# A change to a kernel

A Trainium2 kernel in Tile. Each change is traced through the code before it is run; then its result is given, and at the end why.

## The inputs

From the reference program:

~~~python
D_MODEL = 1024
BATCH = 1
SEQ = 256
DEPTH = 2
GRID_W = 64
CTX_LEN = 256
HEAD_DIM = 64
A_Q_HEADS = 8
A_KV_HEADS = 2
B_HEADS = 4
B_KEY_DIM = 128
B_VAL_DIM = 128
HGRN_CHUNK = 32
C_HEADS = 16
NA_ROWS = 8
NA_COLS = 16
D_FF = 2816
CONV_W = 3
ROPE_THETA = 10000.0
Q_BLOCK = 128
EPS = 1e-6
ATTN_SCALE = HEAD_DIM ** -0.5
HGRN_SCALE = B_KEY_DIM ** -0.5
N_EVEN = (DEPTH + 1) // 2
N_ODD = DEPTH // 2
A_Q_W = A_Q_HEADS * HEAD_DIM
A_KV_W = A_KV_HEADS * HEAD_DIM
B_K_W = B_HEADS * B_KEY_DIM
B_V_W = B_HEADS * B_VAL_DIM
EVEN_IN_W = A_Q_W + 2 * A_KV_W + 3 * B_K_W + 2 * B_V_W
EVEN_SPLITS = (A_Q_W, A_Q_W + A_KV_W, A_Q_W + 2 * A_KV_W, A_Q_W + 2 * A_KV_W + B_K_W,
               A_Q_W + 2 * A_KV_W + 2 * B_K_W, A_Q_W + 2 * A_KV_W + 3 * B_K_W,
               A_Q_W + 2 * A_KV_W + 3 * B_K_W + B_V_W)
EVEN_OUT_W = A_Q_W + B_V_W
C_W = C_HEADS * HEAD_DIM
MOBA_HEAD_DIM = 128
MOBA_HEADS = D_MODEL // (2 * MOBA_HEAD_DIM)
MOBA_BLOCK = 256
MOBA_TOPK = 3
GLA_DV = 128
def setup_inputs(seed=0):
    out = dict(first_inputs(seed))
    for name, value in second_inputs(seed + 1).items():
        if name != "x":
            out[name + "_2"] = value
    return out
def setup_inputs(seed=0):
    import zlib
    import numpy as np
    out = dict(_drawn_inputs(seed))
    spreads = {}
    factors = {'even_q_norm': 3.833,
     'even_k_norm': 3.525,
     'odd_rpb': 4.573,
     'ffn_conv_b': 2.834,
     'rpe_bias_2': 3.447,
     'ev_gk_b_2': 8.0,
     'ev_norm_2': 27.238,
     'od_a_log_2': 3.941,
     'od_norm_2': 31.352}
    for name, (base, spread) in spreads.items():
        noise = np.random.default_rng([zlib.crc32(name.encode()), seed]).standard_normal(out[name].shape)
        drawn = base * np.exp(spread * noise) if base else spread * noise
        out[name] = __import__('jax').numpy.asarray(drawn.astype(out[name].dtype))
    for name, factor in factors.items():
        out[name] = (out[name] * factor).astype(out[name].dtype)
    return out
~~~

## The kernel

This version passes the check below. Parts that the changes do not touch are left out, as marked.

~~~python
import math
from contextlib import ExitStack
from itertools import chain, islice
from types import SimpleNamespace
import numpy as np
import concourse.bass as bass
import concourse.tile as tile
from concourse import mybir
F32 = mybir.dt.float32
F32R = mybir.dt.float32r
BF = mybir.dt.bfloat16
I32 = mybir.dt.int32
# ... lines 13 to 17 left out
P = 128
D = 1024
KC = 8
# ... lines 21 to 24 left out
SPLIT = ("w_in", "w_out", "up", "down", "qkv", "w_out1", "ev", "ev_out", "od", "od_out")
# ... lines 26 to 34 left out
    at = 0
# ... lines 36 to 59 left out
    same = (i // 64) == (j // 64)
# ... lines 61 to 105 left out
    live = list(gens)
# ... lines 107 to 114 left out
def drain(g):
    for _ in g:
        pass
class K:
# ... lines 119 to 133 left out
    def pool(self, name, st, bufs=1):
# ... lines 135 to 165 left out
        self.items, self.issued, self.used, self.live, self.turnto, self.ready = items, 0, 0, {}, 0, None
    def _issue(self):
        key, parts = self.items[self.issued]
        pool = self.ringp
        if self.more and key[0] in ("sh_gu", "sh_d", "gu", "d"):
# ... lines 171 to 176 left out
        self.live[self.issued] = (key, t)
# ... lines 178 to 185 left out
    def weights(self, key):
        self.prefetch()
        k, t = self.live.pop(self.used)
        assert k == key, (k, key)
        self.used += 1
        return t
# ... lines 192 to 201 left out
    def parts(self, key):
        n = 1024 if key[0] == "down" and key[-1] + 4 > FC else 2048
        t = self.weights(key)[:, :n]
# ... lines 205 to 218 left out
    def feat_items(self, key, W, cols):
        return [((key, c0), [self.kmajor(W, 0, KC, c0, 256)]) for c0 in cols]
# ... lines 221 to 232 left out
    def mods(self, l, vecs, wp, bufs, lent=0):
# ... lines 234 to 309 left out
    def after(self, more=None, lag=2):
# ... lines 311 to 318 left out
    def lin_feat(self, w, hT, t0, ntok, f0, evac, kc=KC):
# ... lines 320 to 327 left out
    def lin_tok(self, w, hT, t0, evac, n, kc=KC):
# ... lines 329 to 366 left out
    def feed(self, work, xs, hT, segs):
        n = len(xs) * P
        for k in range(KC):
# ... lines 370 to 373 left out
            for tiles, sc, sh in segs:
                a, b = tiles[0] * P, (tiles[-1] + 1) * P
                self.affine(tmp[:, a:b], ps[:, a:b], sc[:, k:k + 1], sh[:, k:k + 1])
# ... lines 377 to 426 left out
    def moe_items(self, l):
# ... lines 428 to 435 left out
        it = [(("sh_gu", l, h), [
# ... lines 437 to 455 left out
    def second_block(self, st):
# ... lines 457 to 461 left out
        for l in (2, 3):
            if l in self.phases and (l, 0) not in self.modc:
                with ExitStack() as s1:
                    drain(self.mods(l, (0, 1, 2, 4, 3, 5), self.pool("modp", s1), 3))
# ... lines 466 to 519 left out
    def modulation(self, pool, l, i_sc, i_sh, key, kl):
        nc = self.nc
        sc, sh = self.need(self.modc, l, i_sc)[:, 0], self.need(self.modc, l, i_sh)[:, 0]
        a = pool.tile([P, 8], F32, name=self.name("A"))
        if key is None:
            nc.vector.tensor_scalar(a, sc, 1.0, None, op0=OP.add)
            return a, sh
# ... lines 527 to 530 left out
        nc.vector.tensor_add(b, b, sh)
# ... lines 532 to 547 left out
    def layer2(self, yh):
        with ExitStack() as st:
            yT = self.two(yh, [P, KC, T], "yT2", tag="yh", bufs=2)
# ... lines 551 to 555 left out
    def mix_and_moe(self, st, yh, op, l, mix):
        self.more, self.turnto = self.pool("more", st, NMORE), NRING - 1
        drain(mix)
# ... lines 559 to 561 left out
    def moba_gla(self, st, yT, mix):
# ... lines 563 to 580 left out
        wglr = hp.tile([P, KC, P], F32, name="wglr")
        nc.gpsimd.memset(wglr, 0.0)
        nc.gpsimd.dma_start(wglr[:, :, :16], A["ev_w_in_2"][0][:, 3072:3088].rearrange("(c p) f -> p c f", p=P))
        wg = self.two(hp, [P, KC, P], "wglr")
# ... lines 585 to 588 left out
        hT = self.two(hp, [P, KC, T], "hT2")
# ... lines 590 to 644 left out
        drain(aside)
# ... lines 646 to 712 left out
            out[t] = aw.tile([P, 2, 2, P], F32, name=self.name("at"))
# ... lines 714 to 717 left out
    def gla_out(self, aw, got, qe, eb, V, gate, yT):
        nc, kt, S = self.nc, got["kt"], {}
        rest = []
        def state(n):
            t, r = n // 2, (n % 2) * 64
            pu = self.bank()
            for c in range(2):
                for par in range(2):
                    nc.tensor.matmul(pu[par * 64:(par + 1) * 64, c * P:(c + 1) * P],
# ... lines 727 to 729 left out
            if n == 0:
                nc.vector.tensor_copy(s.rearrange("p a b -> p (a b)"), pu[:, :256])
            else:
                for c in range(2):
                    nc.vector.scalar_tensor_tensor(s[:, c], S[n][:, c], eb[:, c, n * 64 + 63:n * 64 + 64], pu[:, c * P:(c + 1) * P],
# ... lines 735 to 754 left out
            for par in range(2):
                p3 = po[par][:, :256].rearrange("p (h d) -> p h d", h=2)
                nc.scalar.activation(sq[:, par::2], p3, AF.Square)
                nc.vector.tensor_tensor(o[:, par::2], p3, gate[:, t].rearrange("p (h d) -> p h d", d=P)[:, par::2], op=OP.mult)
            ss = aw.tile([P, 4], F32, name=self.name("ss"), tag="gss", bufs=2)
            nc.vector.tensor_reduce(ss, sq, axis=AX.X, op=OP.add)
            rs = aw.tile([P, 4], F32, name=self.name("rs"), tag="grs", bufs=2)
            self.rsqrt(aw, rs, ss, 4, 1.0 / 128, 1e-6)
            nc.vector.tensor_tensor(o, o, rs[:, :, None].to_broadcast([P, 4, P]), op=OP.mult)
            rest.append(o)
            yield
        for t, o in enumerate(rest):
            pt = self.bank()
            for k in range(4):
                self.transpose(pt[:, k * P:(k + 1) * P], o[:, k])
            self.turn([a[:, 4:8, t * P:(t + 1) * P] for a in yT], pt.rearrange("p (k q) -> p k q", k=4))
            yield
    def moe(self, st, yh, op, l):
        nc, A, tc = self.nc, self.A, self.tc
        mp = self.pool("moe", st)
        m = SimpleNamespace(l=l)
        tc.keep_in_program_order(nc.scalar.activation(self.scrap, self.mhalf[:, 0:1], AF.Sigmoid))
        m.M = mp.tile([P, 2, 64], F32, name="M")
        m.Wt = mp.tile([P, 2, 64], F32, name="Wt")
        m.pos = mp.tile([P, 2, 64], F32, name="pos")
        m.WH = mp.tile([P, 2, 64], F32R, name="WH")
        m.WL = mp.tile([P, 2, 64], F32R, name="WL")
        m.posT = mp.tile([64, T], BF, name="posT")
        m.identb = mp.tile([64, 64], BF, name="identb")
        nc.vector.tensor_copy(m.identb, self.c("ident")[:64, :64])
        m.lists = mp.tile([1, 64], I32, name="lists")
        m.pw = mp.tile([64, 2, T], F32, name="pw")
        m.Es = mp.tile([64, 3, 32], F32, name="Es")
        m.ones = mp.tile([P, P], F32, name="ones")
        nc.gpsimd.memset(m.ones, 1.0)
        dp = st.enter_context(tc.tile_pool(name=self.name("dram"), bufs=1, space=bass.MemoryType.DRAM))
        m.pd = dp.tile([64, 2, T], F32, name=self.name("pd"))
        m.bd = dp.tile([1, 32], F32, name=self.name("bd"))
        m.G = self.mod_row(op, l + 2, 5, tag="G", bufs=1)
        m.a8, m.b8 = self.mod_cols(mp, l + 2, 4), self.mod_cols(mp, l + 2, 3)
        sts = [mp.tile([P, 16], F32, name=self.name("st")) for _ in range(2)]
        m.acc = [[self.bank() for _ in range(2)] for _ in range(2)]
        m.gp = self.pool("gat", st)
        with ExitStack() as s1:
            rp = self.pool("route", s1)
            hT = rp.tile([P, KC, T], F32, name="hTm")
            rw = rp.tile([P, KC, 64], F32, name="rw")
            nc.gpsimd.dma_start(rw, A["moe_router_w_2"][l].rearrange("(c p) f -> p c f", p=P))
            rb = self.row_bcast(rp, A["moe_router_b_2"][l], 64)
            a, b = self.modulation(rp, l + 2, 4, 3, "ln_mix", l)
            pts = [self.bank() for _ in range(4)]
            for t in range(2):
                for k in range(KC):
                    self.transpose(pts[k // 2][:, (k % 2 * 2 + t) * P:(k % 2 * 2 + t + 1) * P], self.z[t][:, k * P:(k + 1) * P])
            for k in range(KC):
                i = self.affine(hT[:, k], pts[k // 2][:, k % 2 * T:(k % 2 + 1) * T], a[:, k:k + 1], b[:, k:k + 1], "av"[k % 2])
                if k == KC - 2:
                    last = i.ins
            m.hT = hT
            self.route(rp, m, rw, rb, hT)
            m.zH, m.zL = self.two(yh, [P, 2, KC, P], "zt", tag="yh", bufs=2)
            with tc.issue_after(last), tc.issue_after(i.ins):
                for t in range(2):
                    self.split(m.zH[:, t], m.zL[:, t], self.z[t].rearrange("p (q c) -> p c q", c=KC))
            with tc.issue_after(self.lnpow):
                self.finish(rp, A["ln_mix_g_2"][l], A["ln_mix_b_2"][l])
        with ExitStack() as s1:
            wk = self.pool("ex", s1)
            self.experts(wk, m)
            for t in range(2):
                for c in range(2):
                    nc.vector.bn_stats(sts[t][:, c * 6:(c + 1) * 6], m.acc[t][c])
                i = self.norm_rest(self.z[t], sts[t], m.acc[t], t)
                if t == 0:
                    self.hold = i.ins
    def mod_cols(self, pool, l, i):
        t = pool.tile([P, KC], F32, name=self.name("mc"))
        d = self.need(self.modr, l, i)
        self.nc.gpsimd.dma_start(t, bass.AP(tensor=d.tensor, offset=d.offset, ap=[[512, 4], [8, 32], [1, 8]]))
        return t
# ... lines 835 to 845 stand in the diff
        for t in range(2):
            sg, hb = self.act_tiles(m)
            nc.scalar.activation(sg, pu[t][:, :256], AF.Silu)
            nc.vector.tensor_mul(hb.rearrange("p c q -> p (c q)"), sg, pu[t][:, 256:])
            m.shT.append(self.turned(m, hb))
    def act_tiles(self, m):
        return (m.gp.tile([P, 256], F32, name=self.name("sg"), tag="sg", bufs=1),
                m.gp.tile([P, 2, P], F32, name=self.name("hb"), tag="hb", bufs=1))
    def turned(self, m, hb):
        ps = self.bank()
        for c in range(2):
            self.transpose(ps[:, c * P:(c + 1) * P], hb[:, c])
        hbT = m.gp.tile([P, 2, P], F32, name=self.name("hbT"), tag="hbT", bufs=3)
        self.evac(hbT.rearrange("p c s -> p (c s)"), ps[:, :256], "a")
        return hbT
    def shared_down(self, m):
        nc = self.nc
        w = self.weights(("sh_d", m.l)).rearrange("p (c f) -> p c f", f=D)
        with self.tc.issue_after(self.lnpow):
            nc.gpsimd.tensor_tensor(w, w, m.G[:, None, :].to_broadcast([P, 2, D]), op=OP.mult)
        for t in range(2):
            for n in range(2):
                s = slice(n * 512, (n + 1) * 512)
                nc.tensor.matmul(m.acc[t][n], self.c("alpha"), self.x[t][:, s], start=True, stop=False, skip_group_check=True)
                for c in range(2):
                    nc.tensor.matmul(m.acc[t][n], m.shT[t][:, c], w[:, c, s], start=False, stop=False, skip_group_check=True)
    def route(self, rp, m, rw, rb, hT):
        nc = self.nc
        SENT, MARK = -3e38, -2e30
        def tile_(name, n):
            return rp.tile([P, 2, n], F32, name=self.name(name))
        s, sel, g8, gs, top, gm, top6, mk, sm = (tile_(n, w) for n, w in (
            ("s", 64), ("sel", 72), ("g8", 64), ("gs", 16), ("top", 8), ("gm", 16), ("top6", 8), ("mk", 72), ("sm", 2)))
        nc.vector.memset(sel[:, :, 64:], SENT)
        nc.vector.memset(gs[:, :, 8:], SENT)
        ps = [self.bank() for _ in range(2)]
        for t in range(2):
            for k in range(KC):
                i = nc.tensor.matmul(ps[t][:, :64], hT[:, k, t * P:(t + 1) * P], rw[:, k], start=(k == 0), stop=(k == KC - 1))
            nc.scalar.activation(s[:, t], ps[t][:, :64], AF.Sigmoid)
        m.sh = self.shared(m)
        with self.tc.issue_after(i.ins):
            early = next(m.sh)
        nc.vector.tensor_tensor(sel[:, :, :64], s, rb[:, None, :].to_broadcast([P, 2, 64]), op=OP.add)
        for t in range(2):
            for g in range(8):
                nc.vector.max(g8[:, t, g * 8:(g + 1) * 8], sel[:, t, g * 8:(g + 1) * 8])
        nc.vector.tensor_add(gs[:, :, :8], g8[:, :, 0::8], g8[:, :, 1::8])
        for t in range(2):
            nc.vector.max(top[:, t], gs[:, t, :8])
        nc.vector.memset(top[:, :, 4:], SENT)
        for t in range(2):
            nc.vector.match_replace(gm[:, t], in_to_replace=top[:, t], in_values=gs[:, t], imm_value=MARK)
        nc.vector.tensor_scalar(gm[:, :, :8], gm[:, :, :8], MARK, 1e30, op0=OP.is_equal, op1=OP.mult)
        nc.vector.tensor_scalar(gm[:, :, :8], gm[:, :, :8], 1e30, None, op0=OP.subtract)
        for t in range(2):
            s3 = sel[:, t, :64].rearrange("p (g e) -> p g e", e=8)
            nc.vector.tensor_tensor(s3, s3, gm[:, t, :8, None].to_broadcast([P, 8, 8]), op=OP.add)
            nc.vector.max(top6[:, t], sel[:, t, :64])
        nc.vector.memset(top6[:, :, 6:], SENT)
        for t in range(2):
            nc.vector.match_replace(mk[:, t], in_to_replace=top6[:, t], in_values=sel[:, t], imm_value=MARK)
        nc.vector.tensor_scalar(m.M, mk[:, :, :64], MARK, None, op0=OP.is_equal)
        ps = self.bank()
        with self.tc.issue_after(early):
            nc.tensor.matmul(ps[:, :128], self.c("upto"), m.M.rearrange("p t e -> p (t e)"), start=True, stop=False, skip_group_check=True)
        nc.tensor.matmul(ps[:, 64:128], m.ones, m.M[:, 0], start=False, stop=True, skip_group_check=True)
        nc.vector.tensor_tensor(m.pos.rearrange("p t e -> p (t e)"), ps[:, :128], m.M.rearrange("p t e -> p (t e)"), op=OP.mult)
        nc.vector.tensor_mul(m.Wt, s, m.M)
        nc.vector.tensor_reduce(sm[:, :, 0], m.Wt, axis=AX.X, op=OP.add)
        nc.vector.tensor_scalar(sm[:, :, 0], sm[:, :, 0], 1e-20, None, op0=OP.add)
        nc.vector.reciprocal(sm[:, :, 1], sm[:, :, 0])
        for t in range(2):
            nc.vector.tensor_scalar(m.Wt[:, t], m.Wt[:, t], sm[:, t, 1:2], 2.5, op0=OP.mult, op1=OP.mult)
        nc.vector.tensor_copy(m.WH, m.Wt)
        nc.vector.tensor_sub(m.WL, m.Wt, m.WH.bitcast(F32))
    def by_expert(self, m):
        nc, gp, pw, Es = self.nc, m.gp, m.pw, m.Es
        pt = self.bank()
        for t in range(2):
# ... lines 926 to 940 left out
        nc.tensor.matmul(pc[:64, 0:1], self.c("before")[:64, :64], nb[:, 3:4], start=True, stop=True)
# ... lines 942 to 958 left out
        nc.vector.tensor_copy(m.lists[:, 0:32], pc[0:1, 0:32])
        nc.vector.tensor_copy(m.lists[:, 32:33], nf)
        bf = gp.tile([1, 32], F32, name=self.name("bf"))
        nc.vector.tensor_scalar(bf, pc[0:1, 64:96], 1025.0, None, op0=OP.add)
        nc.scalar.dma_start(m.bd, bf)
        self.vreg[m.l] = [nc.sync.value_load(m.lists[0:1, i:i + 1], min_val=0, max_val=63) for i in range(2)]
        yield
    def rows(self, m, O):
        nc = self.nc
        y = m.gp.tile([P, D], F32, name=self.name("yg"), tag="yg", bufs=1)
        x = m.gp.tile([P, D], F32, name=self.name("xg"), tag="xg", bufs=2).rearrange("p (k s) -> p k s", k=KC)
        for g in range(2):
            ps = self.bank()
            n = 0
            for t in range(2):
                for hp in (m.zH, m.zL):
                    nc.tensor.matmul(ps, O[:, t], hp[:, t, g * 4:g * 4 + 4].rearrange("p c q -> p (c q)"), start=(n == 0), stop=(n == 3))
                    n += 1
            self.evac(y[:, g * 512:(g + 1) * 512], ps, "av"[g])
        def after():
            for g in range(2):
                ps = self.bank()
                for k in range(g * 4, g * 4 + 4):
                    self.transpose(ps[:, k % 4 * P:(k % 4 + 1) * P], y[:, k * P:(k + 1) * P])
                for k in range(g * 4, g * 4 + 4):
                    self.affine(x[:, k], ps[:, k % 4 * P:(k % 4 + 1) * P], m.a8[:, k:k + 1], m.b8[:, k:k + 1], "av"[g])
        return x, after
    def experts(self, wk, m):
        nc, l, acc = self.nc, m.l, m.acc
        st = {}
        def turned(dt):
            return m.gp.tile([P, T], dt, name=self.name("OT"), tag="OT", bufs=3)
        def gather(p):
            e = p[0]
            ws = m.gp.tile([P, 2], F32, name=self.name("ws"), tag="ws", bufs=2)
            O = m.gp.tile([P, 2, P], F32R, name=self.name("OH"), tag="OH", bufs=3)
            if e == "v0":
                ps = self.bank()
                for i in range(2):
                    h = slice(i * 64, (i + 1) * 64)
                    nc.tensor.matmul(ps[h, :T], m.Es[:, 0, i:i + 1].to_broadcast([64, 64]), m.pw[:, 0], start=True, stop=True)
                    nc.tensor.matmul(ps[h, T:], m.Es[:, 0, i:i + 1].to_broadcast([64, 64]), m.pw[:, 1], start=True, stop=True)
                pb = self.bank()
                for i in range(2):
                    nc.tensor.matmul(pb[i * 64:(i + 1) * 64, :2], m.Es[:, 1, i:i + 1].to_broadcast([64, 64]), m.Es[:, 2, 0:2],
                                     start=True, stop=True)
                nc.vector.scalar_tensor_tensor(ws[:, 1:2], pb[:, 0:1], 1024.0, self.c("slot"), op0=OP.add, op1=OP.add)
                OF = turned(F32)
                nc.vector.tensor_scalar(OF, ps[:, :T], ws[:, 1:2], None, op0=OP.is_equal)
                OT = turned(F32R)
                nc.vector.tensor_copy(OT, OF)
                pt = self.bank()
                for t in range(2):
                    self.transpose(pt[:, t * P:(t + 1) * P], OF[:, t * P:(t + 1) * P])
                nc.vector.tensor_copy(O.rearrange("p t s -> p (t s)"), pt[:, :T])
                nc.vector.tensor_mul(OF, OF, ps[:, T:])
                nc.vector.tensor_reduce(ws[:, 0:1], OF, axis=AX.X, op=OP.add)
                x, after = self.rows(m, O)
                st[e] = (x, ws, OT)
                return after
            nc.vector.tensor_tensor(O.rearrange("p t (e s) -> p t e s", e=2), self.c("iota")[:, None, None, :].to_broadcast([P, 2, 2, 64]),
                                    m.pos[:, :, e:e + 2, None].to_broadcast([P, 2, 2, 64]), op=OP.is_equal)
            x, after = self.rows(m, O)
            OT = turned(F32R)
            st[e] = (x, ws, OT)
            def rest():
                after()
                ps = self.bank()
                n = 0
                for t in range(2):
                    for W in (m.WH, m.WL):
                        nc.tensor.matmul(ps[:, T:T + 2], O[:, t], W[:, t, e:e + 2], start=(n == 0), stop=(n == 3))
                        n += 1
                for i in range(2):
                    nc.vector.tensor_copy(ws[i * 64:(i + 1) * 64, 0:1], ps[i * 64:(i + 1) * 64, T + i:T + i + 1])
                if e:
                    back(e, OT, ps)
            return rest
        def back(e, OT, ps):
            for i in range(2):
                nc.tensor.matmul(ps[i * 64:(i + 1) * 64, :T], m.identb[:, e + i:e + i + 1].to_broadcast([64, 64]), m.posT,
                                 start=True, stop=True)
            nc.vector.tensor_scalar(OT, ps[:, :T], self.c("slot"), None, op0=OP.is_equal)
        def up(p):
            x, ws, OT = st[p[0]]
            ps = self.bank()
            for k in range(KC):
                if k % 4 == 0:
                    w = [self.weights(("gu", l, e, k // 4)).rearrange("p (w c f) -> p w c f", w=2, f=256) for e in p]
                for i in range(2):
                    nc.tensor.matmul(ps[i * 64:(i + 1) * 64], x[:, k, i * 64:(i + 1) * 64], w[i][:, :, k % 4, :],
                                     start=(k == 0), stop=(k == KC - 1))
            sg, hb = self.act_tiles(m)
            nc.scalar.activation(sg, ps[:, :256], AF.Silu)
            nc.vector.scalar_tensor_tensor(hb.rearrange("p c q -> p q c"), sg.rearrange("p (q c) -> p q c", c=2), ws[:, 0:1],
                                           ps[:, 256:].rearrange("p (q c) -> p q c", c=2), op0=OP.mult, op1=OP.mult)
            return hb
        def down(p, hbT):
            w = [self.weights(("d", l, e)).rearrange("p (c f) -> p c f", f=D) for e in p]
            y = m.gp.tile([P, D], F32, name=self.name("yg"), tag="yg", bufs=1)
            yH = wk.tile([P, D], F32R, name=self.name("yH"), tag="yH", bufs=2)
            yL = wk.tile([P, D], F32R, name=self.name("yL"), tag="yL", bufs=2)
            for n in range(2):
                s = slice(n * 512, (n + 1) * 512)
                ps = self.bank()
                for c in range(2):
                    for i in range(2):
                        nc.tensor.matmul(ps[i * 64:(i + 1) * 64], hbT[:, c, i * 64:(i + 1) * 64], w[i][:, c, s],
                                         start=(c == 0), stop=(c == 1))
                nc.vector.tensor_mul(y[:, s], ps, m.G[:, s])
                self.split(yH[:, s], yL[:, s], y[:, s])
            st[p[0]] = (yH, yL, st[p[0]][2])
        def combine(p):
            yH, yL, OT = st.pop(p[0])
            for t in range(2):
                for y in (yH, yL):
                    for n in range(2):
                        nc.tensor.matmul(acc[t][n], OT[:, t * P:(t + 1) * P], y[:, n * 512:(n + 1) * 512],
                                         start=False, stop=y is yL, skip_group_check=True)
# ... lines 1078 to 1087 stand in the diff
            if j:
                combine(seq[j - 1])
            else:
                self.shared_down(m)
            hbT = self.turned(m, hb)
            if rest:
                rest()
            down(p, hbT)
        combine(seq[-1])
        self.overflow(wk, m)
    def overflow(self, wk, m):
        nc, A, tc, l, acc = self.nc, self.A, self.tc, m.l, m.acc
        ds = bass.ds
        n = nc.values_load(m.lists[0:1, 32:33], min_val=0, max_val=30)
        g, u, d = A["moe_w_gate_2"][l], A["moe_w_up_2"][l], A["moe_w_down_2"][l]
        def quad(tag, dt=F32):
            return (wk if tag in ("yH", "yL") else m.gp).tile([P, D], dt, name=self.name("q"), tag=tag, bufs=1 if tag == "yg" else 2)
        with tc.For_i(0, n, 1) as it:
            e = nc.sync.value_load(m.lists[0:1, ds(it + 2, 1)], min_val=0, max_val=63)
            prow = wk.tile([P, 2, T], F32, name=self.name("prow"))
            nc.sync.dma_start(prow, m.pd[ds(e, 1)].rearrange("o a t -> o (a t)").to_broadcast([P, 2 * T]).rearrange("p (a t) -> p a t", a=2))
            base = wk.tile([P, 1], F32, name=self.name("base"))
            nc.sync.dma_start(base, m.bd[0:1, ds(it + 2, 1)].to_broadcast([P, 1]))
            wgu = []
            for q in range(4):
                t = quad("yH" if q < 2 else "yL").rearrange("p (k w f) -> p k w f", k=2, w=2)
                for i, W in enumerate((g, u)):
                    nc.sync.dma_start(t[:, :, i], W[ds(e, 1)].rearrange("o (p c) f -> (o p) c f", c=8)[:, 2 * q:2 * q + 2])
                wgu.append(t)
            OT = m.gp.tile([P, T], F32, name=self.name("OT"), tag="OT", bufs=3)
            sl = wk.tile([P, 2], F32, name=self.name("slo"))
            nc.vector.tensor_add(sl[:, 0:1], base, self.c("part"))
            nc.vector.tensor_scalar(OT, prow[:, 0], sl[:, 0:1], None, op0=OP.is_equal)
            OTr = m.gp.tile([P, T], F32R, name=self.name("OT"), tag="OT", bufs=3)
            nc.vector.tensor_copy(OTr, OT)
            ps = self.bank()
            for t in range(2):
                self.transpose(ps[:, t * P:(t + 1) * P], OT[:, t * P:(t + 1) * P])
            O = m.gp.tile([P, 2, P], F32R, name=self.name("OH"), tag="OH", bufs=3)
            nc.vector.tensor_copy(O.rearrange("p t s -> p (t s)"), ps[:, :T])
            nc.vector.tensor_mul(OT, OT, prow[:, 1])
            nc.vector.tensor_reduce(sl[:, 1:2], OT, axis=AX.X, op=OP.add)
            x, after = self.rows(m, O)
            after()
            wd = []
            for c in range(2):
                t = quad("xg" if c else "yg")
                nc.sync.dma_start(t, d[ds(e, 1)].rearrange("o (p c) f -> (o p) c f", c=2)[:, c])
                wd.append(t)
            ps = self.bank()
            for k in range(KC):
                nc.tensor.matmul(ps, x[:, k], wgu[k // 2][:, k % 2], start=(k == 0), stop=(k == KC - 1))
            sg, hb = self.act_tiles(m)
            nc.scalar.activation(sg, ps[:, :256], AF.Silu)
            nc.vector.scalar_tensor_tensor(hb.rearrange("p c q -> p q c"), sg.rearrange("p (q c) -> p q c", c=2), sl[:, 1:2],
                                           ps[:, 256:].rearrange("p (q c) -> p q c", c=2), op0=OP.mult, op1=OP.mult)
            hbT = self.turned(m, hb)
            y = quad("xg")
            yH, yL = quad("yH", F32R), quad("yL", F32R)
            for h in range(2):
                s = slice(h * 512, (h + 1) * 512)
                ps = self.bank()
                for c in range(2):
                    nc.tensor.matmul(ps, hbT[:, c], wd[c][:, s], start=(c == 0), stop=(c == 1))
                nc.vector.tensor_mul(y[:, s], ps, m.G[:, s])
                self.split(yH[:, s], yL[:, s], y[:, s])
                for t in range(2):
                    for v in (yH, yL):
                        nc.tensor.matmul(acc[t][h], OTr[:, t * P:(t + 1) * P], v[:, s], start=False, stop=v is yL,
                                         skip_group_check=True)
    def layer3(self, yh):
        with ExitStack() as st:
            yT = self.two(yh, [P, KC, T], "yT3", tag="yh", bufs=2)
            op = self.pool("mo", st)
            mix = self.mix_out(op, 1, "od_out", yT)
            with ExitStack() as s1:
                self.deltanet(s1, yT)
            self.mix_and_moe(st, yh, op, 1, mix)
    def finish(self, pool, g, b):
        for v, op in ((g, OP.mult), (b, OP.add)):
# ... lines 1168 to 1171 left out
    def deltanet(self, st, yT):
# ... lines 1173 to 1178 left out
        def g8(name, dt=F32):
            return gp.tile([P, KC, T], dt, name=self.name(name), tag="g8", bufs=8)
# ... lines 1181 to 1194 left out
        hT = [g8("hT3", F32R) for _ in range(2)]
# ... lines 1196 to 1236 left out
        def feats(c0, evac):
            for c in range(4):
                w = self.pair(("od", c0 + c * 256), 256)
                for i in range(2):
                    drain(self.lin_feat(w, hT, 0, T, i * P, lambda ps: evac(c * 2 + i, ps)))
# ... lines 1242 to 1252 left out
        for which, f in ((1, kf), (0, qf)):
# ... lines 1254 to 1261 left out
            if which:
# ... lines 1263 to 1265 left out
                drain(self.lin_feat(wb, hT, 0, T, 0, decays))
# ... lines 1267 to 1289 left out
        for c in range(2):
            drain(self.lin_rows(("od", 3072 + c * 512), hT, range(2), lambda t, ps: self.silu_gate(
# ... lines 1292 to 1327 left out
        def invert(g):
            s = slice(g * 4, g * 4 + 4)
            for n in range(6):
# ... lines 1331 to 1351 left out
                pu = self.bank()
                for i in range(4):
                    nc.tensor.matmul(pu[:, i * P:(i + 1) * P], w1[:, i], U[:, g * 4 + i], start=True, stop=True)
# ... lines 1355 to 1357 left out
                nc.vector.tensor_tensor(U[:, s].rearrange("p k i -> p (k i)"), U[:, s].rearrange("p k i -> p (k i)"), pu, op=OP.subtract)
# ... lines 1359 to 1402 left out
        after = []
        for n in range(4):
# ... lines 1405 to 1421 left out
            for c in range(2):
# ... lines 1423 to 1436 left out
                if n < 3:
                    pu = self.bank()
                    for i in range(4):
                        h = c * 4 + i
                        nc.tensor.matmul(pu[:, i * P:(i + 1) * P], ke[r:r + 64, t, h], vn[r:r + 64, h], start=True, stop=True)
                    for i in range(4):
                        h = c * 4 + i
                        if n:
                            nc.vector.scalar_tensor_tensor(S[:, h], So[:, h], dl[:, h, n:n + 1], pu[:, i * P:(i + 1) * P],
                                                           op0=OP.mult, op1=OP.add)
                        else:
                            nc.vector.tensor_copy(S[:, h], pu[:, i * P:(i + 1) * P])
# ... lines 1449 to 1465 left out
    def l0_items(self):
        W, km = self.A["even_w_in"][0], self.kmajor
        it = [(("w_in", "aq", j), [
            (lambda t, g=g: t.rearrange("p (c g f) -> p c g f", c=KC, g=2)[:, :, g],
             km(W, 0, KC, (g * 4 + 2 * j) * 64, P)[1]) for g in range(2)]) for j in range(2)]
        it += self.feat_items("w_in", W, (512, 2304, 2560))
        for h in range(4):
            it.append((("w_in", "qf", h), [(lambda t, i=i: t[:, i * D:(i + 1) * D].rearrange("p (c f) -> p c f", f=P),
                                            km(W, 0, KC, 768 + 512 * i + P * h, P)[1]) for i in range(2)]))
# ... lines 1475 to 1482 left out
    def ffn_items(self, l):
        A, km = self.A, self.kmajor
        it = []
        for f in range(FC // 2):
            for half in range(2):
                it.append((("up", l, half, f), [km(A["ffn_w_up"][l], 0, KC, half * DFF + f * 256, 256)]))
# ... lines 1489 to 1524 left out
        at = 0
# ... lines 1526 to 1545 left out
    def first_block(self, st):
# ... lines 1547 to 1561 left out
        drain(self.bg)
    def ab(self, pool, l, v, which):
        nc = self.nc
        m = lambda i: self.need(self.modc, l, i)[:, v]
        if which == "mix":
            w, sc, sh = self.col("pre_mix", 8 * l, 8), m(1), m(0)
        else:
            w, sc, sh = self.col("pre_ffn", 8 * l, 8), m(4), m(3)
        a = pool.tile([P, 8], F32, name=self.name("A"))
        nc.vector.scalar_tensor_tensor(a, sc, 1.0, w, op0=OP.add, op1=OP.mult)
        return a, sh
# ... lines 1573 to 1580 left out
    def layer0(self):
        nc, A, tc = self.nc, self.A, self.tc
        with ExitStack() as st:
# ... lines 1584 to 1587 left out
            hT = self.two(big, [P, KC, 512], "hT0", tag="hT", bufs=2)
            with ExitStack() as s1:
                wk = self.pool("l0n", s1)
                with ExitStack() as s2:
# ... lines 1592 to 1595 left out
                    drain(first)
# ... lines 1597 to 1616 left out
    def out_proj(self, wk, yT, key, toks):
        rows = self.rows_of(wk, len(toks))
        for c in range(2):
            drain(self.lin_rows((key, c * 512), yT, range(len(toks)),
                                lambda t, ps: self.residual(wk, rows[t], c, ps, toks[t][1], toks[t][0])))
    def ffn(self, l, toks):
# ... lines 1623 to 1626 left out
        with ExitStack() as st:
            big = self.pool("ffn", st)
            with ExitStack() as s1:
                hp = self.pool("ffnh", s1)
                hT = self.two(hp, [P, KC, ntok], "hTf")
# ... lines 1632 to 1654 left out
                for f in range(FC // 2):
                    got = []
                    for half in range(2):
                        w = self.pair(("up", l, half, f), 256)
                        for i in range(2):
                            drain(self.lin_feat(w, hT, 0, ntok, i * P, lambda ps: got.append(conv(ps, half * FC + 2 * f + i))))
                            if half:
                                sg = wk.tile([P, ntok], F32, name=self.name("sg"), tag="sg", bufs=2)
# ... lines 1663 to 1688 left out
    def layer1(self):
        nc, A = self.nc, self.A
        with ExitStack() as st:
# ... lines 1692 to 1694 left out
            qT = kp.tile([P, KC, 256], F32, name="qT1")
            kT = kp.tile([P, KC, 512], F32, name="kT1")
            V = kp.tile([P, 4, D], F32, name="V1")
            with ExitStack() as s1:
                hp = self.pool("l1h", s1)
                hT = self.two(hp, [P, KC, 512], "hT1")
# ... lines 1701 to 1715 left out
                for c in range(4):
                    w = self.pair(("qkv", c * 256), 256)
                    for i in range(2):
                        drain(self.lin_feat(w, hT, 256, 256, i * P, lambda ps: nc.scalar.activation(
                            qT[:, 2 * c + i, :], ps, AF.Copy, scale=0.125)))
                for c in range(4):
                    w = self.pair(("qkv", 1024 + c * 256), 256)
                    for i in range(2):
                        drain(self.lin_feat(w, hT, 0, 512, i * P, lambda ps: self.evac(kT[:, 2 * c + i, :], ps)))
                for c in range(2):
                    drain(self.lin_rows(("qkv", 2048 + c * 512), hT, range(4),
                                        lambda t, ps: self.evac(V[:, t, c * 512:(c + 1) * 512], ps)))
            with ExitStack() as s1:
                yp = self.pool("l1y", s1)
                yT = self.two(yp, [P, KC, 256], "yT1")
# ... lines 1731 to 1788 left out
    def even_mixer(self, st, big, hT):
# ... lines 1790 to 1806 left out
        for i, c0 in enumerate((2304, 2560)):
            drain(tok_cols(wtile(c0), lambda t, ps: self.evac(V[:, t, i * 256:(i + 1) * 256], ps)))
# ... lines 1809 to 1816 left out
        with ExitStack() as s1:
            att = self.even_attend(hk, qT, kT, va)
            self.even_heads(s1, hT, V, wtile, gates(), att)
            drain(att)
        yT = self.two(big, [P, KC, 512], "yT0", tag="hT", bufs=2)
# ... lines 1822 to 1834 left out
    def even_qkv(self, st, wtile, tok_cols, qT, kT, va):
# ... lines 1836 to 1885 left out
        for j in range(2):
            drain(tok_cols(wtile("aq", j), q_cols(j)))
        drain(tok_cols(wtile(512), kv_cols))
        self.flush()
    def even_heads(self, st, hT, V, wtile, gates, att):
# ... lines 1891 to 1914 left out
        def hgrn_head(h):
# ... lines 1916 to 1992 left out
            for d in range(2):
# ... lines 1994 to 1999 left out
                pu = self.bank()
                for i, w in enumerate(order[d][:3]):
                    nc.tensor.matmul(pu[:, i * P:(i + 1) * P], kt[:, i], V[:, w, h * P:(h + 1) * P],
                                     start=True, stop=True)
                yield
                for i in range(3):
                    s = hw.tile([P, P], F32, name=self.name("S"), tag="S", bufs=8)
                    if i == 0:
                        nc.vector.tensor_copy(s, pu[:, :P])
                    else:
                        w = order[d][i]
                        nc.vector.scalar_tensor_tensor(s, S[d, order[d][i]], tot[d][:, w:w + 1], pu[:, i * P:(i + 1) * P],
# ... lines 2012 to 2038 left out
        for h in range(4):
# ... lines 2040 to 2045 left out
            else:
                drain(g)
# ... lines 2048 to 2050 left out
        bufs = [b[:, i * 512:(i + 1) * 512] for b in self.xc for i in range(2)]
# ... lines 2052 to 2103 left out
~~~

## The check

Each version is built for the chip and then run in the instruction-level simulator with its race detector on. The run must end, and the outputs must be finite and agree with the reference within bounds. A version can fail by a data race, a semaphore race, a deadlock, NaN or inf, wrong values, a read of memory that it has not written, or a refusal by the build. The simulator fills memory that was never written with NaN and refuses most reads of bytes that still belong to an earlier tile. Tile gives a tile its slot at its first write; tiles of one tag take their slots in the order in which the code first writes them, while other ready work may be reordered; a deadlock over slots is found when the kernel is built.

## Change 1, to the kernel above

~~~diff
--- before.py
+++ after.py
@@ -835,11 +835,11 @@
     def shared(self, m):
         nc = self.nc
         pu = [m.acc[t][0] for t in range(2)]
+        w = [self.weights(("sh_gu", m.l, h)).rearrange("p (w c f) -> p w c f", w=2, f=256) for h in range(2)]
         for h in range(2):
-            w = self.weights(("sh_gu", m.l, h)).rearrange("p (w c f) -> p w c f", w=2, f=256)
             for t in range(2):
                 for k in range(h * 4, h * 4 + 4):
-                    i = nc.tensor.matmul(pu[t], m.hT[:, k, t * P:(t + 1) * P], w[:, :, k % 4, :], start=(k == 0), stop=(k == KC - 1))
+                    i = nc.tensor.matmul(pu[t], m.hT[:, k, t * P:(t + 1) * P], w[h][:, :, k % 4, :], start=(k == 0), stop=(k == KC - 1))
             if not h:
                 yield i.ins
         m.shT = []
@@ -1078,10 +1078,10 @@
         seq = self.pairs()
         first = gather(seq[0])
         first()
-        drain(m.sh)
         for j, p in enumerate(seq):
             hb = up(p)
             if not j:
+                drain(m.sh)
                 drain(self.by_expert(m))
                 back(0, st[0][2], self.bank())
             rest = gather(seq[j + 1]) if j + 1 < len(seq) else None
~~~

### Trace

1. Hunk 1 (`shared`): both `("sh_gu", l, h)` ring tiles are taken at the first `next(m.sh)`. The matmuls index `w[h]` and still write `pu[t] = m.acc[t][0]`. Hunk 2 (`experts`): `drain(m.sh)` moves from before the loop to j = 0, after `hb = up(p)` and before `by_expert`. It touches the second shared half, the tags "sg" (bufs=1), "hb" (bufs=1) and "hbT" (bufs=3), the banks that `turned` takes, and the ring tiles.

2. Does the key order still hold in `assert k == key`? Before: sh_gu 0 in `route`, sh_gu 1 at the drain, then `gu` in `up`, then `sh_d` in `shared_down`. After: sh_gu 0 and sh_gu 1 in `route`, then `gu`, then `sh_d`. The sequence is the same, so the assertion holds.

3. Are the new operands right? `w` is a list of two [P, 2, 4, 256] views. `w[0][:, :, k % 4, :]` serves k = 0..3 and `w[1]` serves k = 4..7, giving 512 moving columns and one 2 KiB bank. `m.hT` is read as before. The pool "route" closes before the second half reads `m.hT` in both versions. That late read is a dependency on the tile, and `m.hT` now stays needed past `up`. A pool allocated over it, "ex", would have its writes wait; `yH` is first written in `down`, later in program order than the drain, so this adds no cycle by itself.

4. Is the accumulation in `m.acc[t][0]` disturbed? The group starts at k = 0 in `route` and stops at k = 7 in the drain. `up` writes `ps = self.bank()`, another live tile and so another bank. `shared_down` restarts acc with start=True only after the shared activations have read `pu[t]`. The PSUM bits are therefore sound: a start clears only its own bank.

5. Can the ring stall? sh_gu 1 is now released only after matmuls that follow `up` in the code, while `up(seq[0])` takes further `gu` tiles. The ring's size and `prefetch` are in left-out lines, so this stays undecided.

6. Next the single-slot activation tiles, at j = 0. `up(p)` calls `act_tiles` and gets sgA, hbA. `nc.scalar.activation(sg, ps[:, :256], AF.Silu)` writes sgA and the `scalar_tensor_tensor` reads it and writes hbA. sgA has no later reader, so the "sg" slot becomes free.
   hbA is returned. Its only reader is the transpose in `hbT = self.turned(m, hb)`, which stands after `by_expert`, `back`, `gather(seq[1])` and `shared_down`.

7. Between these now comes the drain. Its t = 0 trip calls `act_tiles` and gets hbB, tag "hb", bufs=1. `nc.vector.tensor_mul(hb..., sg, pu[t][:, 256:])` is hbB's first write, so it needs the slot that hbA holds. hbA is released only after its two transposes. Formerly hbB and hbC (t = 1) were written and turned before `up` wrote hbA, and the one slot passed cleanly along.

8. Could the scheduler pull hbA's transposes ahead of hbB's write, since such work may be reordered? They write a tile from `self.bank()`. The drain's own `turned(m, hb)` takes its bank earlier in the code, first written by transposes that read hbB. If banks share one tag, hbA's bank must be first written after hbB's bank, and hbB's bank needs hbB. The cycle is: hbB's write → hbA's release → transpose of hbA → its bank, behind hbB's bank → transpose of hbB → hbB's write.

9. Does the definition of `bank` being left out reopen this? Four acc banks stay live out of 8, leaving at most four. Between hbB's turn and hbA's turn come the second shared turn, `pt` and `pc` in `by_expert`, the `back` bank, and two banks in `rows` for the next pair. That is more than four tiles, so the turn of hbA lies beyond a full round of banks. A rotation over separate tags could loosen the order of step 8, but the printed lines offer nothing that moves hbA's reader forward across all of these.

10. Would the "hbT" tag close the matter otherwise? shT[0], shT[1] and the turned hbA fill three slots in code order, so hbA's evacuation also follows both shared ones. It does not itself hold hbA, which is released by the transposes alone.

11. Remaining place: `back(0, st[0][2], self.bank())` and `by_expert` keep their mutual order, and `m.posT` is untouched by the move.

12. Weighing: keys, shapes and PSUM flags hold; the ring is undecided. The certain structural fault is the one "hb" slot, claimed by the shared half while `up`'s result still waits for its reader further down. The forecast is a slot deadlock found when the kernel is built, before anything runs.

Verdict before the run: it deadlocks (chance of passing: 4 in 100).

### Result

The version deadlocked.

~~~text
DeadlockException: Deadlock detected!
Tile w_1948_12889 (needed by I-12890, InstDMACopy from kernel.py::176) is waiting for a slot of tag 'w' of pool 'ring_1' (bufs=7); all of that tag's slots are held by w_1847_12435, w_1848_12437, w_1849_12440, w_1850_12443, w_1851_12446, w_1852_12449, w_1886_12559.
Tile OH_2007_13151 (needed by I-13152, InstTensorTensor from kernel.py::1019) is waiting for a slot of tag 'OH' of pool 'gat_1866' (bufs=3); all of that tag's slots are held by OH_1928_12799, OH_1955_12921, OH_1981_13036.
Tile hb_1911_12717 (needed by I-12719, InstTensorTensor from kernel.py::849) is waiting for a slot of tag 'hb' of pool 'gat_1866' (bufs=1); all of that tag's slots are held by hb_1909_12705.
Tile sg_1914_12725 (needed by I-12727, InstActivation from kernel.py::848) is waiting for a slot of tag 'sg' of pool 'gat_1866' (bufs=1); all of that tag's slots are held by sg_1910_12716.
Tile w_1940_12864 (needed by I-12865, InstDMACopy from kernel.py::176) is waiting for a slot of tag 'w' of pool 'more_1837' (bufs=7); all of that tag's slots are held by w_1845_12431, w_1846_12433, w_1904_12676, w_1905_12679, w_1906_12690, w_1907_12693, w_1934_12816.
If the tiles on a line above must be live at the same time, raise bufs= for their tag or give some of them another tag.
  line 2099, in kernel: with tile.TileContext(nc, schedule_with_timeline_sim=True) as tc:
~~~

## Trying a fix

Step 7 found it: hb_1909 is the result of `up`, and hb_1911 (line 849) is the shared half's t = 0 tile, refused the one "hb" slot. sg_1914 (line 848) waits behind it on sg_1910. The remedy is turning hb_1909 before the shared activations, without extra space.

~~~diff
--- before.py
+++ after.py
@@ -841,6 +841,5 @@
                 for k in range(h * 4, h * 4 + 4):
                     i = nc.tensor.matmul(pu[t], m.hT[:, k, t * P:(t + 1) * P], w[h][:, :, k % 4, :], start=(k == 0), stop=(k == KC - 1))
-            if not h:
-                yield i.ins
+            yield i.ins
         m.shT = []
         for t in range(2):
@@ -1082,4 +1081,6 @@
             hb = up(p)
             if not j:
+                next(m.sh)
+                hbT = self.turned(m, hb)
                 drain(m.sh)
                 drain(self.by_expert(m))
@@ -1088,7 +1089,7 @@
             if j:
                 combine(seq[j - 1])
+                hbT = self.turned(m, hb)
             else:
                 self.shared_down(m)
-            hbT = self.turned(m, hb)
             if rest:
                 rest()
~~~

The second shared matmuls still follow `up`; then its "hb" is turned and released before either shared activation claims the slot. The three "hbT" slots hold this turn and both `shT` tiles; the next turn comes after `down` and `shared_down`. No space is added. The "w" and "OH" lines likely only queue behind this fault; a stall there that it hid is the remaining risk. Chance of passing: 88 in 100.

The patched version passed the check.

The run confirms on the simulator, not on a chip, that turning `up`'s result earlier cures the fault. At j = 0 this gives up the later place of that turn, behind `by_expert`, `gather` and `shared_down`; the late shared matmuls stay. One phrase of the forecast is wrong: "before either shared activation claims the slot". The multiplies claim "hb"; the activations claim "sg". The three hunks were tested only together.

## Why change 1 failed

A slot of a `bufs=1` tag passes on only after the last reader of the tile in it, so a second writer placed between a tile's write and that reader waits for work behind itself, unless the reader can run ahead. That tiles of one tag are first written in code order comes from the check's description; the release after the readers is how Tile frees a slot. Before the change, both shared tiles were turned before `up` ran.

On a chip. The build stops while the instructions are being ordered, so no program exists and nothing reaches a chip.

The trace in hindsight. The forecast was right. Steps 6 and 7 decided it, naming the holder and the waiting write that the message prints. Step 8 rested on a guess that banks share one tag, and step 9 on the unprinted `bank`; its printed count stands: one second shared turn, `pt`, `pc`, the `back` bank and two in `rows` make at least six, above four. The message lists no bank: hb_1909 still in its slot shows that its turn had not finished ahead of the moved block, but not what held that turn back. Step 5 left the ring undecided: the message shows both rings waiting, but the patched version keeps the early fetch of both `sh_gu` tiles and still has the second shared matmuls after `up`'s in the code, so the ring was not the cause. The trace did not name the "sg" wait at the second shared trip, which follows from the blocked multiply.

To carry over. When a block that takes tiles of a tag is moved, check whether all of the tag's slots can be held, at the block's first write, by tiles whose last readers now stand behind that write, and whether one of those tiles can still have all its readers run ahead of it. With `bufs=1` a single such tile is enough.
